# A change to a kernel

A Trainium2 kernel in Tile for eight cores. Each change is traced through the code before it is run; then its result is given, and at the end why.

## The inputs

From the reference program:

~~~python
D_MODEL = 1024
BATCH = 1
SEQ = 1024
DEPTH = 2
GRID_W = 64
CTX_LEN = 256
EPS = 1e-6
Q_BLOCK = 128
ROPE_THETA = 10000.0
F32 = jnp.float32
POOL_WINDOWS = (2, 4, 8, 16)
POOL_GROUP = D_MODEL // 8
POOL_WIDTH = POOL_GROUP * len(POOL_WINDOWS)
DIFF_HEADS = 4
DIFF_HEAD_DIM = 64
DIFF_V_DIM = 2 * DIFF_HEAD_DIM
DIFF_QK_WIDTH = DIFF_HEADS * 2 * DIFF_HEAD_DIM
DIFF_WIDTH = DIFF_HEADS * DIFF_V_DIM
AB_IN_WIDTH = POOL_WIDTH + 2 * DIFF_QK_WIDTH + DIFF_WIDTH
AB_OUT_WIDTH = POOL_WIDTH + DIFF_WIDTH
MLA_HEADS = 16
MLA_NOPE = 64
MLA_ROPE = 32
MLA_QK = MLA_NOPE + MLA_ROPE
MLA_V = 64
MLA_Q_RANK = 384
MLA_KV_RANK = 256
FFN_HIDDEN = -(-(8 * D_MODEL) // (3 * 256)) * 256
N_AB = (DEPTH + 1) // 2
N_MLA = DEPTH // 2
kernel_name = "hybrid_pool_diffattn_mla_prefix_dit"
~~~

The reference program's inputs, by name, type and shape, before any split over the cores:

~~~text
x: bfloat16 [1, 1024, 1024]
c: bfloat16 [1, 1024]
ctx: bfloat16 [1, 256, 1024]
c_ctx: bfloat16 [1024]
mod_w: bfloat16 [2, 1024, 6144]
mod_b: bfloat16 [2, 6144]
norm_mix_g: bfloat16 [2, 1024]
norm_ffn_g: bfloat16 [2, 1024]
ffn_w_gate: bfloat16 [2, 1024, 2816]
ffn_w_up: bfloat16 [2, 1024, 2816]
ffn_w_down: bfloat16 [2, 2816, 1024]
ab_w_in: bfloat16 [1, 1024, 2048]
ab_w_out: bfloat16 [1, 1024, 1024]
pool_w: bfloat16 [1, 4, 128, 128]
pool_scale: bfloat16 [1, 512]
diff_q_norm_g: bfloat16 [1, 64]
diff_k_norm_g: bfloat16 [1, 64]
diff_lam_q1: bfloat16 [1, 64]
diff_lam_k1: bfloat16 [1, 64]
diff_lam_q2: bfloat16 [1, 64]
diff_lam_k2: bfloat16 [1, 64]
diff_subln_g: bfloat16 [1, 128]
mla_w_dq: bfloat16 [1, 1024, 384]
mla_q_lat_g: bfloat16 [1, 384]
mla_w_uq: bfloat16 [1, 384, 1536]
mla_w_dkv: bfloat16 [1, 1024, 288]
mla_kv_lat_g: bfloat16 [1, 256]
mla_w_ukv: bfloat16 [1, 256, 2048]
mla_q_norm_g: bfloat16 [1, 96]
mla_k_norm_g: bfloat16 [1, 96]
mla_w_out: bfloat16 [1, 1024, 1024]
~~~

## The kernel

This version passes the check below. Parts that the changes do not touch are left out, as marked.

~~~python
import numpy as np
import concourse.bass as bass
from concourse import mybir
F32 = mybir.dt.float32
BF = mybir.dt.bfloat16
F16 = mybir.dt.float16
FR = mybir.dt.float32r
AF = mybir.ActivationFunctionType
OP = mybir.AluOpType
AX = mybir.AxisListType
ET = mybir.EngineType
P = 128
EPS = 1e-6
GROUPS = [list(range(8))]
KB = 1024
def input_shard_spec():
    return {}
def _rope_tables(n_freq):
    f = (10000.0 ** (-np.arange(n_freq, dtype=np.float32) / np.float32(n_freq))).astype(np.float32)
    t = np.arange(1024)
    ang = np.concatenate([(t // 64).astype(np.float32)[:, None] * f, (t % 64).astype(np.float32)[:, None] * f], -1)
    n = 2 * n_freq
    out = np.zeros((P, 2, 10, n), np.float32)
    out[:, 0, :2] = 1.0
    out[:, 0, 2:] = np.cos(ang).reshape(8, P, n).transpose(1, 0, 2)
    out[:, 1, 2:] = np.sin(ang).reshape(8, P, n).transpose(1, 0, 2)
    return out
# ... lines 28 to 31 left out
        def full(n):
            m = np.zeros((n, n), np.float32)
            for t in range(n):
                lo, hi = max(t - w // 2, 0), min(t - w // 2 + w, n)
                m[lo:hi, t] = 1.0 / (hi - lo)
                m[t, t] -= 1.0
            return m
# ... lines 39 to 45 left out
_SZ = {F32: 4, FR: 4, BF: 2, F16: 2}
class Arena:
    def __init__(self, pool, lo, hi):
        self.pool, self.lo, self.hi, self.cur = pool, lo, hi, lo
    def t(self, shape, dt, name, bufs=1):
        n = _SZ[dt]
        for s in shape[1:]:
            n *= s
        n = (n + 31) // 32 * 32
        assert self.cur + n * bufs <= self.hi, (name, self.cur, n * bufs, self.hi)
        off = self.cur
        self.cur += n * bufs
        if bufs == 1:
            return self.pool.tile(shape, dt, name=name, tag=name, offset=off, bufs=1)
        return [self.pool.tile(shape, dt, name=f"{name}_{i}", tag=f"{name}_{i}", offset=off + i * n, bufs=1) for i in range(bufs)]
def kernel(tc, ins, outs):
    nc = tc.nc
    V, A, G, T, SY = nc.vector, nc.scalar, nc.gpsimd, nc.tensor, nc.sync
    out = outs[0]
    def bc(ap, axis, n):
        u = ap.unsqueeze(axis)
        s = list(u.shape)
        s[axis] = n
        return u.to_broadcast(s)
    def allgather(pairs):
        with tc.collective(replica_groups=GROUPS, shared_outs=[d for d, _ in pairs], sems=1) as cc:
            (rv,) = cc.sems
            for d, s in pairs:
                cc.remote_dma_broadcast_einops(d, s, remote_sem=rv, repeat="R p f -> S p R f")
            cc.wait_inc(rv, 16 * len(pairs), acquire=[d for d, _ in pairs])
    def alltoall(dst, src):
        with tc.collective(replica_groups=GROUPS, shared_outs=[dst], sems=1) as cc:
            (rv,) = cc.sems
            cc.remote_dma_broadcast_einops(dst, src, remote_sem=rv, rearrange="R p S f -> S p R f")
            cc.wait_inc(rv, 16, acquire=[dst])
    def rsqrt(dst, src, scale, tmp):
        A.activation(tmp, src, AF.Ln, bias=epsc[0:src.shape[0], :], scale=scale)
        A.activation(dst, tmp, AF.Exp, scale=-0.5)
    def dep(a, b, sync=True):
        tc.add_manual_dep(a.ins, b.ins.name, mybir.DependencyInfo(
            mybir.DependencyClass.Sync if sync else mybir.DependencyClass.NoSync, mybir.DependencyReason.DATA), reason="order")
# ... lines 87 to 92 left out
    with ExitStack() as es:
# ... lines 94 to 96 left out
        def bank(i, shape, dt, name):
            return psp.tile(shape, dt, name=name, tag=f"b{i}", bufs=1)
        NRING, NG = 8, 11
        RING0, WD0, LW0, C0, TOP = 0, 64 * KB, 108 * KB, 137 * KB, 196 * KB
        A.preload_act_table_set("natural_log_exp_and_others")
        ident32 = pp.tile([P, P], F32, name="ident32")
        identb = pp.tile([P, P], BF, name="identb")
        ident16 = pp.tile([P, P], F16, name="ident16")
        onesr = pp.tile([P, P], FR, name="onesr")
        epsc = pp.tile([P, 1], F32, name="epsc")
        rowsA = pp.tile([48, P], BF, name="rowsA")
        rowsB = pp.tile([96, P], BF, name="rowsB")
# ... lines 109 to 118 left out
        vecA = pp.tile([P, 48], F32, name="vecA")
        vecB = pp.tile([P, 96], F32, name="vecB")
        mv = pp.tile([P, 8, 4], F16, name="mv")
        modl = [pp.tile([P, 48, 2], F32, name=f"mod{l}") for l in range(2)]
        G1 = [pp.tile([P, 8, 2], F32, name=f"G1_{l}") for l in range(2)]
        G2 = [pp.tile([P, 8, 2], F32, name=f"G2_{l}") for l in range(2)]
        neglam = pp.tile([P, 1], F32, name="neglam")
        sublng = pp.tile([P, 1], F32, name="sublng")
        hT = pp.tile([P, 8, 160], F32, name="hT")
        sh1 = pp.tile([P, 8, 2], F16, name="sh1")
        shF = [pp.tile([P, 8, 2], F16, name=f"shF{l}") for l in range(2)]
        brow = pp.tile([2, 672], F16, name="brow")
        brT = [pp.tile([2, 2, 512], F16, name="brT")]
        cbt = [pp.tile([P, 4, 2], F16, name=f"cbt{i}") for i in range(4)]
        msk = pp.tile([2, 160], F32, name="msk")
        lg = pp.tile([5, P], BF, name="lg")
        def wslice(w, lo, n):
            return w[:, bass.ds(lo, n)].rearrange("(k p) f -> p k f", p=P)
# ... lines 137 to 194 left out
        PQ = l0.t([P, 10, 320], F32, "PQ")
        qkn = l0.t([P, 10, 2, 65], F32, "qkn")
        UD = l0.t([P, 10, 2, 64], F16, "UD")
        VA = l0.t([P, 10, 129], F16, "VA")
        QT = l0.t([P, 1280], FR, "QT")
        KT = l0.t([P, 1280], FR, "KT")
# ... lines 201 to 210 left out
        def gated(d):
            if gate[0] is not None:
                dep(d, gate[0])
            if chain[0] is not None:
                dep(d, chain[0], False)
            if chain_on[0]:
                chain[0] = d
            return d
        def warm(n, bk, nm, after=None):
            pj = bank(bk, [P, 4, 128], F32, "warm" + nm)
            for i in range(n):
                w_ = T.matmul(pj[:], ident16[:], bc(ident16[:], 1, 4), start=True, stop=True)
                if after is not None and i == 0:
                    dep(w_, after)
        def mod_mms(pm, wm, parts):
            for hf in range(2):
                for q in range(8 * parts):
                    k, hl = q // parts, q % parts
                    T.matmul(pm[:, hf * 2:hf * 2 + 2], wm[:, k, hf * 128:(hf + 1) * 128], mv[:, k, hl * 2:hl * 2 + 2],
                             start=(q == 0), stop=(q == 8 * parts - 1))
        def rope_tab(i, hf):
            sl = slice(hf * 32, hf * 32 + 32)
            so = slice(32 - hf * 32, 64 - hf * 32)
            V.tensor_tensor(tC[:, :, i, sl], rope0[:, 0], bc(growf[:, i, sl], 1, 10), OP.mult)
            G.tensor_tensor(tS[:, :, i, sl], rope0[:, 1], bc((ngrow if hf == 0 else growf)[:, i, so], 1, 10), OP.mult)
        pj_ = {}
        def proj_mm(t, bk, ks):
            if t not in pj_:
                pj_[t] = bank(bk, [P, 512], F32, f"pj{t}")
            for k in ks:
                st_ = aCc[:, k, t * 128:(t + 1) * 128] if t < 2 else aL[k // 4][:, t - 2, k % 4, :]
                T.matmul(pj_[t][:, 0:320], st_, wall[:, k, :], start=(k == 0), stop=(k == 7))
        def proj_ev(t, eng=None):
            if eng is V:
                return V.tensor_copy(PQ[:, t], pj_[t][:, 0:320])
            return A.activation(PQ[:, t], pj_[t][:, 0:320], AF.Copy)
        def rope_a(g, n):
            s = slice(2 * g, 2 * g + 2)
            sq, t1, t2 = sq_[n % 2], t1_[n % 2], t2_[n % 2]
            A.activation(sq[:], PQ[:, s, 0:128], AF.Square)
            src_ = PQ[:, s, 0:128].rearrange("p t (b d) -> p t b d", b=2)
            G.tensor_tensor(t2[:, :, :, 0:32], src_[:, :, :, 32:64], tS[:, s, :, 0:32], OP.mult)
            G.tensor_tensor(t2[:, :, :, 32:64], src_[:, :, :, 0:32], tS[:, s, :, 32:64], OP.mult)
            V.tensor_tensor(t1[:], PQ[:, s, 0:128], tC[:, s].rearrange("p t b d -> p t (b d)"), OP.mult)
            return V.reduce_sum(ssq[:, s], sq[:].rearrange("p t (b d) -> p t b d", b=2), axis=AX.X)
        def rope_b(g, n):
            s = slice(2 * g, 2 * g + 2)
            t1, t2 = t1_[n % 2], t2_[n % 2]
            rsqrt(ssq[:, s], ssq[:, s], 1.0 / 64, lnq[:, s])
            V.tensor_tensor(t1[:], t1[:], t2[:].rearrange("p t b d -> p t (b d)"), OP.add)
            V.tensor_tensor(qkn[:, s, :, 0:64], t1[:].rearrange("p t (b d) -> p t b d", b=2), bc(ssq[:, s], 3, 64), OP.mult)
        def uv(g):
            s = slice(2 * g, 2 * g + 2)
            G.tensor_copy(VA[:, s, 0:128], PQ[:, s, 192:320])
            G.tensor_copy(UD[:, s], bc(PQ[:, s, 128:192], 2, 2))
        def tr_pair(g, n):
            pt = bank(6 + n % 2, [P, 2, 2, 128], F32, f"ptq{g}")
            for b in range(2):
                for i in range(2):
                    T.transpose(out=pt[0:65, b, i, :], in_=qkn[:, 2 * g + i, b, :], identity=ident32[:])
            A.activation(KT[0:65, g * 256:(g + 1) * 256], pt[0:65, 1].rearrange("p a b -> p (a b)"), AF.Copy)
            if n % 2:
                V.tensor_copy(QT[0:65, g * 256:(g + 1) * 256], pt[0:65, 0].rearrange("p a b -> p (a b)"))
            else:
                A.activation(QT[0:65, g * 256:(g + 1) * 256], pt[0:65, 0].rearrange("p a b -> p (a b)"), AF.Copy)
# ... lines 276 to 387 left out
        PT_ = wdA.t([P, 10, 256], F16, "PT", bufs=2)
# ... lines 389 to 402 left out
        def load_gu(l, c, part=None):
            if part == 1:
                gated(SY.dma_start(out=wu_t[l, c][:], in_=ins["ffn_w_up"][l, :, c * 256:(c + 1) * 256].rearrange("(k p) f -> p k f", p=P)))
                return
            o = RING0 + (c % NRING) * 8 * KB
            g_ = big.tile([P, 8, 256], BF, name=f"wg{l}_{c}", tag=f"wg{l}_{c}", offset=o, bufs=1)
            u_ = big.tile([P, 8, 256], BF, name=f"wu{l}_{c}", tag=f"wu{l}_{c}", offset=o + 4 * KB, bufs=1)
            gated(SY.dma_start(out=g_[:], in_=ins["ffn_w_gate"][l, :, c * 256:(c + 1) * 256].rearrange("(k p) f -> p k f", p=P)))
            if part is None:
                gated(SY.dma_start(out=u_[:], in_=ins["ffn_w_up"][l, :, c * 256:(c + 1) * 256].rearrange("(k p) f -> p k f", p=P)))
            wg_t[l, c], wu_t[l, c] = g_, u_
# ... lines 414 to 421 left out
        def l1_latent_loads():
            gated(SY.dma_start(out=wdkv[:], in_=ins["mla_w_dkv"][0].rearrange("(k p) f -> p k f", p=P)))
            gated(SY.dma_start(out=wdq[:], in_=ins["mla_w_dq"][0].rearrange("(k p) f -> p k f", p=P)))
            gated(SY.dma_start(out=wukv[:], in_=wslice(ins["mla_w_ukv"][0], pid * 256, 256)))
            gated(SY.dma_start(out=wuq[:], in_=wslice(ins["mla_w_uq"][0], pid * 192, 192)))
            gated(SY.dma_start(out=lg[0:2, :], in_=ins["mla_kv_lat_g"][0].rearrange("(k p) -> k p", p=P)))
            gated(SY.dma_start(out=lg[2:5, :], in_=ins["mla_q_lat_g"][0].rearrange("(k p) -> k p", p=P)))
# ... lines 429 to 444 left out
        def mod_blocks(bs):
            if bs[0] == 0:
                anch["pm"] = bank(5, [P, 5, 4], F32, "pmx")
            pm = anch["pm"]
            for b in bs:
                mod_mms(pm[:, b], wmx[:, b], 1)
            if bs[-1] == 4:
                anch["pool"] = V.tensor_copy(msx[:].rearrange("p (b f) -> p b f", b=5), pm[:])
# ... lines 453 to 479 left out
        def nk(u):
            return 2 if u == 0 else 10
        def max_pieces(n, after=None):
# ... lines 483 to 489 left out
                    def f(qi=qi, t=t, c=c, nch=nch):
                        w = min(512, w_all - c * 512)
                        sn = bank(sncnt[0] % 3, [P, 512], F32, f"sn{sncnt[0]}")
                        sncnt[0] += 1
                        T.matmul(sn[:, 0:w], QT[:, t * 128:(t + 1) * 128], KT[:, c * 512:c * 512 + w], start=True, stop=True)
                        mxt = mx_[(2 * n + qi) % 3]
                        r_ = V.reduce_max(mxt[:, c:c + 1], sn[:, 0:w], axis=AX.X)
                        if after is not None:
                            dep(r_, after)
                        if c == nch - 1:
                            V.reduce_max(mn_[n % 3][:, qi, 64:65], mxt[:, 0:nch], axis=AX.X, negate=True)
                    out_.append(f)
            return out_
        def max_tr(n):
            u = units[n]
            pm = bank(6, [P, 2, 128], F32, f"pmn{n}")
            for qi in range(2):
                T.transpose(out=pm[0:65, qi, :], in_=mn_[n % 3][:, qi, :], identity=ident32[:])
            A.activation(QT[64:65, u * 256:(u + 1) * 256], pm[64:65].rearrange("p a b -> p (a b)"), AF.Copy)
        def st_group(n, g):
            u = units[n]
            st = bank(3 + stcnt[0] % 2, [P, 2, 256], F32, f"st{stcnt[0]}")
            stcnt[0] += 1
            for j in range(2):
                i = 2 * g + j
                T.matmul(st[:, j, :], KT[:, i * 128:(i + 1) * 128], QT[:, u * 256:(u + 1) * 256], start=True, stop=True)
            return A.activation(PT_[n % 2][:, 2 * g:2 * g + 2, :], st[:], AF.Exp)
# ... lines 517 to 522 left out
                    def f(qi=qi, i=i):
                        T.matmul(po[:, qi, 0:129], PT_[n % 2][:, i, qi * 128:(qi + 1) * 128], VA[:, i, :], start=(i == 0), stop=(i == nk(u) - 1))
                    out_.append(f)
            def fin():
                V.reciprocal(rc_[n % 2][:].unsqueeze(2), po[:, :, 128:129])
                V.tensor_tensor(on_[n % 2][:], po[:, :, 0:128], bc(rc_[n % 2][:], 2, 128), OP.mult)
            def tr():
                pt = bank(6, [P, 2, 128], F16, f"pto{n}")
                for qi in range(2):
                    T.transpose(out=pt[:, qi, :], in_=on_[n % 2][:, qi, :], identity=ident16[:])
                if u == 0:
                    A.activation(osend[:, :, 128:160], pt[:].rearrange("p t (s f) -> p (t s) f", s=4), AF.Copy)
                else:
                    A.activation(osend[:, 2 * u - 2:2 * u, 0:128], pt[:], AF.Copy)
            return out_, fin, tr
        pw_ = {}
        def wo_mm(ms, ks):
            for m in ms:
                if m // 3 not in pw_:
                    pw_[m // 3] = bank(m // 3, [P, 3, 160], F32, f"pwo{m // 3}")
            for k in ks:
                for m in ms:
                    w_ = T.matmul(pw_[m // 3][:, m % 3, :], wo[:, k, m * 128:(m + 1) * 128], mix[:, k, :], start=(k == 0 and m % 3 == 0),
                                  stop=(k == 7), skip_group_check=True)
            return w_
# ... lines 548 to 553 left out
            def mm(i):
                if i == 0:
                    t[0] = bank(bks[0], [P, 4, 2], F32, "c" + nm)
                w_, j, wd_ = tl[i]
                for k in range(8):
                    l_ = T.matmul(t[0][0:wd_, i, 0:nv], w_[:, k, j:j + wd_], col[:, k, 0:nv], start=(k == 0), stop=(k == 7))
                if i == n - 1:
                    full = n if wd_ == 128 else n - 1
                    V.tensor_copy(cb_[:, 0:full, 0:nv], t[0][:, 0:full, 0:nv])
                    if full < n:
                        V.tensor_copy(cb_[0:wd_, full, 0:nv], t[0][0:wd_, full, 0:nv])
                return l_
            def row():
                pr = bank(bks[1], [2, 512], F32, nm)
                for i, (_, _, wd_) in enumerate(tl):
                    T.matmul(pr[0:nv, i * 128:i * 128 + wd_], cb_[0:wd_, i, 0:nv], ident16[0:wd_, 0:wd_], start=True, stop=True)
                m = (n - 1) * 128 + tl[-1][2]
                V.tensor_copy(dst[:, off:off + m], pr[0:nv, 0:m])
            return [lambda i=i: mm(i) for i in range(n)] + [row]
        brF = {0: brT[0], 1: brT[0][0:1]}
        def ffn_bias(l, c, bks):
            return row_bias(f"pfb{l}_{c}", bks, 2 if l == 0 else 1, shF[l], (wg_t[l, c], wu_t[l, c]), brF[l][:, c], 0)
        def spread(ops, n):
            for _ in range(min(n, len(ops))):
                ops.pop(0)()
        def ffn_tiles(l, NT, ar):
            t = {}
            t["fT"] = ar.t([P, 8, NT], F16, f"fT{l}")
            t["hid"] = ar.t([P, 22, NT], F16, f"hid{l}")
            return t
        wd_t = {}
        stt = {}
        def load_wd(l, b):
            w_ = big.tile([P, 22, 256], BF, name=f"wd{l}_{b}", tag=f"wd{l}_{b}", offset=WD0 + b * 11 * KB, bufs=1)
            for q in range(2):
                gated(SY.dma_start(out=w_[:, q * 11:(q + 1) * 11], in_=ins["ffn_w_down"][l, q * 1408:(q + 1) * 1408, b * 256:(b + 1) * 256].rearrange("(k p) f -> p k f", p=P)))
            wd_t[l, b] = w_
        def ffn(l, NT, ar, tt, residual, started, after_gu, pre_block, after_block):
# ... lines 592 to 606 left out
            def gu_banks(c):
                bg, bu = (((1, 3), (2, 4), (5, 6)) if l else ((3, 4), (0, 1), (5, 6)))[c % 3]
                pgu[c] = (bank(bg, [P, 2, NT], F32, f"pg{l}_{c}"), bank(bu, [P, 2, NT], F32, f"pu{l}_{c}"))
            ORD = [0, 3, 6, 1, 4, 7, 2, 5]
            def gu_k(c, k, src, fin):
                for w_, p_ in zip((wg_t[l, c], wu_t[l, c]), pgu[c]):
                    for i in range(2):
                        T.matmul(p_[:, i, :], w_[:, k, i * 128:(i + 1) * 128], src[:, k, :], start=(k == ORD[0] and i == 0), stop=(fin and k == ORD[7]),
                                 skip_group_check=True)
            def first(k):
                if k == ORD[0]:
                    gu_banks(0)
                T.matmul(pss[:, 0:NT], onesr[:], hsq[:, k], start=(k == ORD[0]), stop=(k == ORD[7]))
                gu_k(0, k, hGf, False)
            LAG = 3
# ... lines 622 to 702 left out
        def l1_loads():
# ... lines 704 to 713 left out
            wo1 = st1["wo1"] = big.tile([P, 8, 1024], BF, name="wo1", tag="wo1", offset=LW0, bufs=1)
# ... lines 715 to 745 left out
        def l1_lat():
            lgT, wukf, wuqf = st1["lgT"], st1["wukf"], st1["wuqf"]
            plg = bank(7, [P, 512], BF, "plg")
            T.transpose(out=plg[:, 0:5], in_=lg[:, :], identity=identb[0:5, 0:5])
            V.tensor_copy(lgT[:], plg[:, 0:5])
            st1["row"]()
            for i in range(2):
                G.tensor_scalar(st1["wukf"][:, i], wukv[:, i], lgT[:, i:i + 1], None, op0=OP.mult)
            for i in range(3):
                G.tensor_scalar(st1["wuqf"][:, i], wuq[:, i], lgT[:, 2 + i:3 + i], None, op0=OP.mult)
        def l1_down_banks():
            st1["pss"] = bank(0, [P, 512], F32, "pss1")
            st1["pc"] = bank(1, [P, 2, 160], F32, "pc")
            st1["pkr"] = bank(2, [P, 512], F32, "pkr")
            st1["pq"] = bank(3, [P, 3, 128], F32, "pq")
        def l1_scale(ar, m):
            hG, hsq = st1["hG"], st1["hsq1"][m]
            V.tensor_scalar(hG[:, m, 0:128], hT[:, m, 0:128], G1[1][:, m, 0:1], None, op0=OP.mult)
            V.tensor_scalar(hG[:, m, 128:160], hT[:, m, 128:160], G1[1][:, m, 1:2], None, op0=OP.mult)
            A.activation(hsq[:], hT[:, m], AF.Square)
        def l1_down(ar, m):
            hG, hsq = st1["hG"], st1["hsq1"][m]
            if m == 0:
                l1_down_banks()
            T.matmul(st1["pss"][:, 0:160], onesr[:], hsq[:], start=(m == 0), stop=(m == 7))
            for i in range(2):
                T.matmul(st1["pc"][:, i, :], wdkv[:, m, i * 128:(i + 1) * 128], hG[:, m, :], start=(m == 0 and i == 0), stop=False, skip_group_check=True)
            T.matmul(st1["pkr"][0:32, 0:160], wdkv[:, m, 256:288], hG[:, m, :], start=(m == 0), stop=False, skip_group_check=True)
            for i in range(3):
                T.matmul(st1["pq"][:, i, :], wdq[:, m, i * 128:(i + 1) * 128], hG[:, m, 0:128], start=(m == 0 and i == 0), stop=False, skip_group_check=True)
# ... lines 776 to 808 left out
            def res(m):
                wo_mm([m], range(4, 8))
                p_ = pw_[m // 3][:, m % 3, :]
                V.scalar_tensor_tensor(hT[:, m, 0:128], p_[:, 0:128], modl[0][:, 16 + m, 0:1], xTo[:, m, 0:128], op0=OP.mult, op1=OP.add)
                V.scalar_tensor_tensor(hT[:, m, 128:160], p_[:, 128:160], modl[0][:, 16 + m, 1:2], xTo[:, m, 128:160], op0=OP.mult, op1=OP.add)
            ffn(0, 160, ar0, f0t, res, l1_loads, l1_lat, l1_scale, l1_down)
        NU = len(units)
# ... lines 816 to 900 left out
        with tc.manual_schedule(engines={ET.PE}):
# ... lines 902 to 924 left out
            KN = cb.t([P, 10, 2, 97], F16, "KN")
            QN = cb.t([P, 8, 2, 97], F16, "QN")
# ... lines 927 to 957 left out
        def ctile(t, c):
            if t < 2:
                return cctx[:, c].rearrange("p r f -> p (r f)")[:, t * 128:(t + 1) * 128]
            return cv[:, t - 2, c, 0:128]
        def krtile(t):
            if t < 2:
                return krctx[:].rearrange("p r f -> p (r f)")[:, t * 128:(t + 1) * 128]
            return krall[:, t - 2, 0:128]
# ... lines 966 to 972 left out
        def sskp(g):
            return ssk[0][:, 2 * g:2 * g + 2] if g < 3 else ssk[1][:, 2 * g - 6:2 * g - 4]
        def k_rs(i):
            s = slice(0, 6) if i == 0 else slice(6, 10)
            V.tensor_tensor(ssk[i][:], ssk[i][:], bc(ssr[:, s], 2, 2), OP.add)
            rsqrt(ssk[i][:], ssk[i][:], 1.0 / 96, lnk[i][:])
            G.tensor_tensor(KN[:, s, 0, 64:96], kr1[:, s], bc(ssk[i][:, :, 0], 2, 32), OP.mult)
        def k_rope1(i):
            s = slice(0, 6) if i == 0 else slice(6, 10)
            V.tensor_tensor(KN[:, s, 1, 64:96], kr1[:, s], bc(ssk[i][:, :, 1], 2, 32), OP.mult)
# ... lines 983 to 990 left out
        def k_mm(g, n):
            pk = bank(n, [P, 2, 256], F32, f"pk{g}")
            for i in range(2):
                t = 2 * g + i
                for c in range(2):
                    T.matmul(pk[:, i, :], ctile(t, c), wukf[:, c, :], start=(c == 0), stop=(c == 1))
            pkv[g] = pk[:].rearrange("p t (h d) -> p t h d", h=2)
        def k_sq(g, n):
            A.activation(ksq_[n % 3][:], pkv[g][:, :, :, 0:64], AF.Square)
            V.reduce_sum(sskp(g), ksq_[n % 3][:], axis=AX.X)
        def k_va(g):
            A.activation(VA1[:, 2 * g:2 * g + 2, :, 0:64], pkv[g][:, :, :, 64:128], AF.Copy)
        def k_n(g):
            s = slice(2 * g, 2 * g + 2)
            V.tensor_tensor(KN[:, s, :, 0:64], pkv[g][:, :, :, 0:64], bc(sskp(g), 3, 64), OP.mult)
        def k_tr(g, n):
            ptk[g] = bank(6 - n % 2, [P, 4, 128], F16, f"ptk{g}")
            for i in range(2):
                for h in range(2):
                    T.transpose(out=ptk[g][0:97, h * 2 + i, :], in_=KN[:, 2 * g + i, h, :], identity=ident16[:])
        def k_ev(g, eng):
            dst, src = KT1[0:97, :, g * 256:(g + 1) * 256], ptk[g][0:97].rearrange("p (h t) f -> p h (t f)", h=2)
            if eng is V:
                V.tensor_scalar(dst, src, gcol[:, 0:1], None, op0=OP.mult)
            else:
                A.activation(dst, src, AF.Copy, scale=gcol[:, 0:1])
        qv = qall[:].rearrange("p r (i f) -> p r i f", i=3)
        def q_mm(g, bk):
            pq2 = bank(bk, [P, 2, 256], F32, f"pq2{g}")
            for i in range(2):
                for c in range(3):
                    T.matmul(pq2[:, i, 0:192], qv[:, 2 * g + i, c, :], wuqf[:, c, :], start=(c == 0), stop=(c == 2))
            pq4[g] = pq2[:, :, 0:192].rearrange("p t (h d) -> p t h d", h=2)
        def q_sq(g):
            s = slice(2 * g, 2 * g + 2)
            qs2, qb, qt = qs2_[g % 2], qb_[g % 2], qt_[g % 2]
            A.activation(qb[:], pq4[g], AF.Copy)
            qg = A.activation(qs2[:], pq4[g], AF.Square)
            st1.setdefault("qgate", qg)
            G.tensor_tensor(qt[:, 0], qb[:, :, :, 64:96], bc(tCq[:, s], 2, 2), OP.mult)
            G.tensor_tensor(qt[:, 1, :, :, 0:16], qb[:, :, :, 80:96], bc(tSq[:, s, 0:16], 2, 2), OP.mult)
            G.tensor_tensor(qt[:, 1, :, :, 16:32], qb[:, :, :, 64:80], bc(tSq[:, s, 16:32], 2, 2), OP.mult)
            G.tensor_tensor(qt[:, 0], qt[:, 0], qt[:, 1], OP.add)
        def q_red(g):
            s = slice(2 * g, 2 * g + 2)
            r_ = V.reduce_sum(ssQ[:, s], qs2_[g % 2][:], axis=AX.X)
            if lm[1] is not None:
                dep(r_, lm[1], False)
            rsqrt(ssQ[:, s], ssQ[:, s], 1.0 / 96, lnQ[:, s])
        def q_n(g):
            s = slice(2 * g, 2 * g + 2)
            e = V if g < 2 else G
            e.tensor_tensor(QN[:, s, :, 0:64], qb_[g % 2][:, :, :, 0:64], bc(ssQ[:, s], 3, 64), OP.mult)
            e.tensor_tensor(QN[:, s, :, 64:96], qt_[g % 2][:, 0], bc(ssQ[:, s], 3, 32), OP.mult)
        def q_tr(g, bk=6):
            pt = bank(bk, [P, 4, 128], F16, f"ptq1{g}")
            for i in range(2):
                for h in range(2):
                    T.transpose(out=pt[0:97, h * 2 + i, :], in_=QN[:, 2 * g + i, h, :], identity=ident16[:])
            A.activation(QT1[0:97, :, g * 256:(g + 1) * 256], pt[0:97].rearrange("p (h t) f -> p h (t f)", h=2), AF.Copy)
        def q_rest(g):
            q_mm(g, 7)
            q_sq(g)
            q_red(g)
            q_n(g)
        with tc.manual_schedule(engines={ET.PE, ET.Activation, ET.DVE, ET.Pool}):
            warm(6, 4, "k", qo)
            A.activation(krctx[:], krall[:, :, 128:160], AF.Copy)
            V.tensor_copy(cctx[:], cv[:, :, :, 128:160].rearrange("p r i f -> p i r f"))
            pk2 = bank(5, [P, 10, 32], F32, "pk2")
            k_mm(1, 0)
            for t in [2, 3, 4, 5, 6, 7, 8, 9, 0, 1]:
                T.matmul(pk2[:, t, :], krtile(t), ident16[0:32, 0:32], start=True, stop=True)
            k_mm(2, 1)
            k_mm(0, 2)
            k_mm(3, 3)
            k_mm(4, 4)
            q_mm(0, 7)
            warm(6, 6, "l")
            k_sq(1, 0)
            A.activation(krs[:], pk2[:], AF.Square)
            A.activation(krt[:], pk2[:], AF.Copy)
            V.reduce_sum(ssr[:], krs[:], axis=AX.X)
            G.tensor_tensor(kr2[:, :, 0:16], krt[:, :, 16:32], tSk[:, :, 0:16], OP.mult)
            G.tensor_tensor(kr2[:, :, 16:32], krt[:, :, 0:16], tSk[:, :, 16:32], OP.mult)
            k_sq(2, 1)
            V.tensor_tensor(kr1[:], krt[:], tCk[:], OP.mult)
            k_sq(0, 2)
            V.tensor_tensor(kr1[:], kr1[:], kr2[:], OP.add)
            k_rs(0)
            k_n(1)
            k_sq(3, 0)
            k_rope1(0)
            k_sq(4, 1)
            q_sq(0)
            k_n(2)
            k_n(0)
            k_tr(1, 0)
            k_ev(1, A)
            k_tr(2, 1)
            warm(3, 7, "n2")
            k_rs(1)
            k_ev(2, V)
            k_va(1)
            q_red(0)
            warm(2, 7, "n0")
            k_tr(0, 2)
            k_ev(0, A)
            k_n(3)
            k_rope1(1)
            k_n(4)
            warm(1, 7, "n1")
            k_tr(3, 3)
            k_ev(3, A)
            q_n(0)
            k_va(2)
            k_tr(4, 4)
            k_ev(4, V)
            warm(1, 7, "n3")
            q_tr(0, 5)
            k_va(0)
            warm(2, 7, "n4")
            k_va(3)
            k_va(4)
        gate[0] = st1["qgate"]
        for c in range(NRING):
            load_gu(1, c)
        for b in range(4):
            load_wd(1, b)
        at = Arena(big, C0, C0 + 20 * KB)
        osend1 = at.t([P, 8, 128], F16, "osend1")
        orecv1 = at.t([P, 8, 128], F16, "orecv1")
        PT1 = at.t([P, 10, 2, 128], F16, "PT1", bufs=2)
        mx1 = at.t([P, 2, 3], F32, "mx1", bufs=3)
        on1 = at.t([P, 2, 64], F16, "on1", bufs=2)
        rc1 = at.t([P, 2], F32, "rc1", bufs=2)
        cnt = [0, 0]
        def mx_pieces(t):
            out_ = []
            for h in range(2):
                for c in range(2):
                    def f(h=h, c=c):
                        sn = bank(cnt[0] % 3, [P, 512], F32, f"s1n{cnt[0]}")
                        cnt[0] += 1
                        T.matmul(sn[:], QT1[:, h, t * 128:(t + 1) * 128], KT1[:, h, c * 512:(c + 1) * 512], start=True, stop=True)
                        r_ = V.reduce_max(mx1[t % 3][:, h, c:c + 1], sn[:], axis=AX.X)
                        if lm[0] is not None:
                            dep(r_, lm[0], False)
                            lm[0] = None
                    out_.append(f)
            def f2():
                sn = bank(cnt[0] % 3, [P, 2, 256], F32, f"s1n{cnt[0]}")
                cnt[0] += 1
                for h in range(2):
                    T.matmul(sn[:, h, :], QT1[:, h, t * 128:(t + 1) * 128], KT1[:, h, 1024:1280], start=True, stop=True)
                V.reduce_max(mx1[t % 3][:, :, 2:3], sn[:], axis=AX.X)
                lm[0] = lm[1] = V.reduce_max(mn1[t % 3][:, :, 96:97], mx1[t % 3][:], axis=AX.X, negate=True)
            out_.append(f2)
            return out_
        def mx_tr(t):
            pm = bank(6, [P, 2, 128], F16, f"p1mn{t}")
            for h in range(2):
                T.transpose(out=pm[0:97, h, :], in_=mn1[t % 3][:, h, :], identity=ident16[:])
            A.activation(QT1[96:97, :, t * 128:(t + 1) * 128], pm[96:97], AF.Copy)
        def st1_group(t, g):
            st = bank(3 + cnt[1] % 2, [P, 2, 2, 128], F32, f"s1t{cnt[1]}")
            cnt[1] += 1
            for j in range(2):
                for h in range(2):
                    i = 2 * g + j
                    T.matmul(st[:, j, h, :], KT1[:, h, i * 128:(i + 1) * 128], QT1[:, h, t * 128:(t + 1) * 128], start=True, stop=True)
            A.activation(PT1[t % 2][:, 2 * g:2 * g + 2], st[:], AF.Exp)
        def pv1_pieces(t):
            po = bank(5, [P, 2, 256], F32, f"p1o{t}")
            out_ = []
            for h in range(2):
                for i in range(10):
                    def f(h=h, i=i):
                        T.matmul(po[:, h, 0:65], PT1[t % 2][:, i, h, :], VA1[:, i, h, :], start=(i == 0), stop=(i == 9))
                    out_.append(f)
            def fin():
                V.reciprocal(rc1[t % 2][:].unsqueeze(2), po[:, :, 64:65])
                for h in range(2):
                    A.activation(on1[t % 2][:, h], po[:, h, 0:64], AF.Copy, scale=rc1[t % 2][:, h:h + 1])
            def tr():
                pt = bank(7, [P, 128], F16, f"p1to{t}")
                T.transpose(out=pt[:], in_=on1[t % 2][:].rearrange("p h d -> p (h d)"), identity=ident16[:])
                A.activation(osend1[:, t, :], pt[:], AF.Copy)
            return out_, fin, tr
        fo = {}
        def finish_block(ar, m):
            gi, h = m // 2, m % 2
            if h == 0:
                fo[gi] = (bank(7 if gi % 2 else 0, [P, 256], F32, f"pfo{gi}"), ar.t([P, 256], BF, f"fo{gi}"), ar.t([P, 8, 256], BF, f"fr{gi}"))
            po, f_, fr = fo[gi]
            hs = slice(h * 128, h * 128 + 128)
            T.transpose(out=po[:, hs], in_=hT[:, m, 0:128], identity=ident32[:])
            if gi == 3:
                A.activation(f_[:, hs], po[:, hs], AF.Copy)
            elif h == 1:
                A.activation(f_[:], po[:], AF.Copy)
            if m == 1:
                allgather([(fr[:], f_[:])])
                store(0)
            elif m == 7:
                with tc.collective(replica_groups=GROUPS, shared_outs=[fo[i][2][:] for i in (1, 2, 3)], sems=3) as cc:
                    rv = cc.sems
                    def send(i):
                        cc.remote_dma_broadcast_einops(fo[i][2][:], fo[i][1][:], remote_sem=rv[i - 1], repeat="R p f -> S p R f")
                    send(1)
                    send(2)
                    cc.wait_inc(rv[0], 16, acquire=[fo[1][2][:]])
                    send(3)
                    for i in (2, 3):
                        cc.wait_inc(rv[i - 1], 16, acquire=[fo[i][2][:]])
                for i in (1, 2, 3):
                    store(i)
        def store(g):
            return SY.dma_start(out=out[0, :, g * 256:g * 256 + 256].rearrange("(r p) f -> p r f", p=P), in_=fo[g][2][:])
        def after_attn1():
            ar1 = Arena(big, C0 + 4 * KB, TOP)
            f1t = ffn_tiles(1, 128, ar1)
            spread(bops1, 99)
            spread(bops2, 99)
            def res(m):
                p_ = bank((6, 5, 7)[m // 3], [P, 128], F32, f"pw1{m}")
                for k in range(8):
                    T.matmul(p_[:], st1["wo1"][:, k, m * 128:(m + 1) * 128], orecv1[:, k, :], start=(k == 0), stop=(k == 7))
                V.scalar_tensor_tensor(hT[:, m, 0:128], p_[:], modl[1][:, 16 + m, 0:1], hT[:, m, 0:128], op0=OP.mult, op1=OP.add)
            ffn(1, 128, ar1, f1t, res, lambda: None, lambda: None, lambda ar, m: None, finish_block)
        with tc.manual_schedule(engines={ET.PE}):
            for n, f in enumerate(mx_pieces(0)):
                f()
            bops1, bops2, started1 = [], [], []
            mq = [f for t in range(1, 8) for f in mx_pieces(t)]
            q_rest(1)
            for _ in range(2):
                mq.pop(0)()
            warm(3, 4, "f")
            mx_tr(0)
            warm(2, 4, "h")
            prev = ptr = None
            for t in range(8):
                pv, fin, tr = prev if prev else ([], None, None)
                for g in range(5):
                    st1_group(t, g)
                    if (t, g) in ((0, 2), (1, 4), (3, 4)):
                        q_tr(1 + (t + 1) // 2)
                    if (t, g) in ((0, 4), (2, 3)):
                        q_rest(2 + t // 2)
                    if not mq and not started1:
                        started1.append(1)
                        b0_, b1_ = ffn_bias(1, 0, (0, 1)), ffn_bias(1, 1, (2, 0))
                        bops1 += b0_[:-1]
                        bops2 += b1_[0:1] + b0_[-1:] + b1_[1:]
                    spread(bops1, 1)
                    if g == 3 and t + 1 < 8:
                        mx_tr(t + 1)
                    if g == 2 and ptr:
                        ptr()
                    for _ in range(min(5, len(pv))):
                        pv.pop(0)()
                    if fin and not pv:
                        fin()
                        fin = None
                    for _ in range(2 if t == 0 and g > 1 else 1):
                        if mq:
                            mq.pop(0)()
                ptr = tr
                prev = pv1_pieces(t)
            pv, fin, tr = prev
            for f in pv:
                f()
            ptr()
            fin()
            tr()
            alltoall(orecv1[:], osend1[:])
            after_attn1()
~~~

## The check

Each version is built for the chip and then run in the instruction-level simulator with its race detector on. The run must end, and the outputs must be finite and agree with the reference within bounds. A version can fail by a data race, a semaphore race, a deadlock, NaN or inf, wrong values, a read of memory that it has not written, or a refusal by the build. The simulator fills memory that was never written with NaN and refuses most reads of bytes that still belong to an earlier tile. Tile gives a tile its slot at its first write; tiles of one tag take their slots in the order in which the code first writes them, while other ready work may be reordered; a deadlock over slots is found when the kernel is built.

## Change 1, to the kernel above

~~~diff
--- before.py
+++ after.py
@@ -1234,10 +1234,10 @@
                 pv, fin, tr = prev if prev else ([], None, None)
                 for g in range(5):
                     st1_group(t, g)
-                    if (t, g) in ((0, 2), (1, 4), (3, 4)):
+                    if (t, g) in ((0, 2), (1, 4), (2, 4)):
                         q_tr(1 + (t + 1) // 2)
-                    if (t, g) in ((0, 4), (2, 3)):
-                        q_rest(2 + t // 2)
+                    if (t, g) in ((0, 4), (1, 3)):
+                        q_rest(2 + (t + 1) // 2)
                     if not mq and not started1:
                         started1.append(1)
                         b0_, b1_ = ffn_bias(1, 0, (0, 1)), ffn_bias(1, 1, (2, 0))
~~~

### Trace

1. Hunk by hunk.
 - First pair: the third trigger of `q_tr(1 + (t + 1) // 2)` moves from (3, 4) to (2, 4). It touches bank 6, `QN` and `QT1` columns.
 - Second pair: the second trigger of `q_rest` moves from (2, 3) to (1, 3), and its argument changes from `2 + t // 2` to `2 + (t + 1) // 2`. It touches bank 7, `qb_`, `qs2_`, `qt_`, `ssQ` and `QN`.

2. `q_rest` indices. Before: (0,4) gives 2 and (2,3) gives 2 + 1 = 3. After: (0,4) gives 2 + 1//2 = 2 and (1,3) gives 2 + 2//2 = 3. Groups 2 and 3 are still each computed once; with `q_mm(0, 7)`, `q_sq(0)`, `q_red(0)`, `q_n(0)` and `q_rest(1)` all four groups reach `QN`. This argument was adapted correctly.

3. Does the earlier `q_rest(3)` clobber anything? It uses parity 1 of `qb_`, `qs2_` and `qt_`, last used by group 1. `q_n(1)` was issued inside `q_rest(1)`, before the t loop, so the reuse is an ordinary WAR dependency that Tile tracks. `QN[:, 6:8]` is disjoint from group 2's `QN[:, 4:6]`.

4. Bank 7 around (1,3). `pq22` is first written at (0,4) and read by the two activations of `q_sq(2)`; `pq23` follows at (1,3). The other bank 7 user in this loop is `p1to{t}` in `tr()`. `ptr` is None through t=0 and t=1, and `tr` of tile 0 first runs at (2,2). The order of first writes is therefore pq22, pq23, p1to0, and each release depends on ACT reads of the earlier tile. No cycle appears. `dep(r_, lm[1], False)` points to an already issued reduce, so it points backward.

5. `q_tr` indices, with the unchanged expression `1 + (t + 1) // 2`.
 - (0,2): 1 + 1//2 = 1.
 - (1,4): 1 + 2//2 = 2.
 - Old (3,4): 1 + 4//2 = 3.
 - New (2,4): 1 + 3//2 = 1 + 1 = 2.
 So after the change the calls are `q_tr(0, 5)`, `q_tr(1)`, `q_tr(2)`, `q_tr(2)`. `q_tr(3)` is never called.

6. Is the second `q_tr(2)` itself harmful? It rewrites `QT1[0:97, :, 512:768]` from the unchanged `QN[:, 4:6]`, the same values. Row 96 for tiles 4 and 5 is reset too, but `mx_tr(4)` comes at (3,3) and `mx_tr(5)` at (4,3), both later than (2,4). The numbers survive. It also asks for a second tile named `ptq12` in tag b6; whether a repeated name matters is not shown, so nothing rests on it.

7. Who else writes `QT1` columns 768:1024? The printed writers are `q_tr`, by `QT1[0:97, :, g * 256:(g + 1) * 256]`, and `mx_tr`, by `QT1[96:97, :, t * 128:(t + 1) * 128]`. For g=3 the first never runs. `mx_tr(6)` and `mx_tr(7)` fill row 96 only. Rows 0 to 95 of those columns have no printed writer. The allocation and any initial fill of `QT1` are left out.

8. First reader. `mq` holds 5 pieces for each of tiles 1 to 7, 35 in all. Two are popped before the loop; t=0 pops 1+1+2+2+2 = 8, making 10 (tiles 1 and 2). t=1 pops tile 3, t=2 tile 4, t=3 tile 5. At (4,0) the pop is the first piece of tile 6: `T.matmul(sn[:], QT1[:, h, t * 128:(t + 1) * 128], ...)` with columns 768:896. In the passing code `q_tr(3)` at (3,4) comes just before this. Now nothing printed has filled rows 0 to 95. Later, `st1_group(6, g)` and `st1_group(7, g)` read the same missing columns.

9. What form does this take? The bytes under that part of `QT1` are either never written or left by an earlier occupant of the region; the simulator fills the former with NaN and refuses the latter. Only if the unseen lines wrote those bytes of `QT1`, as a complete clearing would, would it turn into finite wrong values for tiles 6 and 7. Such a clearing is not needed where `q_tr` fills whole columns of rows 0 to 96.

10. Weighing. The moved `q_rest` closes in steps 2 to 4, and the repeated `q_tr(2)` is harmless in value. The missing `q_tr(3)` holds on every schedule: the index expression was fitted to t=3 and yields 2 at t=2. Expected first failure: the tile 6 max matmul reads `QT1` columns that were never written. Wrong values come second, if the tile was cleared.

Verdict before the run: it reads memory that it has not written, or goes out of bounds (chance of passing: 2 in 100).

### Result

The version read memory that it had not written, or went out of bounds.

~~~text
concourse.bass_interp.WorkerFailure: Worker process crashed during simulation: 1 (exit code 1), 2 (exit code 1), 3 (exit code 1), 4 (exit code 1), 5 (exit code 1), 6 (exit code 1), 7 (exit code 1), 8 (exit code 1)
Worker 1 raised RuntimeError: Attempt to read data for sbuf tensor QT1_2305 (id: 205) accessed memory that's potentially conflicting with
- KT_204 (line 59, id: 79)
(The other workers' errors are in this exception's `raised`, and on stderr.)
~~~

## Trying a fix

Steps 5, 7 and 8 already found this fault: q_tr(3) never runs. The message's QT1_2305 (id: 205) is the tile whose columns 768:1024 it should fill, and KT_204 (id: 79, its line 59) is the earlier occupant whose bytes are still there, the second form in step 9.

~~~diff
--- before.py
+++ after.py
@@ -1236,5 +1236,5 @@
                     st1_group(t, g)
                     if (t, g) in ((0, 2), (1, 4), (2, 4)):
-                        q_tr(1 + (t + 1) // 2)
+                        q_tr(1 + t)
                     if (t, g) in ((0, 4), (1, 3)):
                         q_rest(2 + (t + 1) // 2)
~~~

With 1 + t the triggers (0, 2), (1, 4) and (2, 4) give groups 1, 2 and 3, each once. q_rest(3) at (1, 3) fills QN[:, 6:8] before q_tr(3), and tile 6 is first read at (4, 0). Row 96 of tiles 6 and 7 is written later by mx_tr. Bank 6 gets q_tr(3) after mx_tr(3), whose evacuation is already issued, so no cycle is expected. The earlier q_rest(3) on bank 7 remains the small risk. Chance of passing: 91 in 100.

The patched version passed the check.

The run confirms that `q_tr(1 + t)` gives groups 1, 2 and 3 at (0, 2), (1, 4) and (2, 4), and that the earlier `q_rest(3)` brings no cycle; the patched version was not run on a chip. The patch cures the fault by filling the missing columns. It keeps both moved triggers and adds no ordering edge. Putting the trigger (3, 4) back would also bring back `q_tr(3)`, but it would undo that half of the change. The two pairs of changed lines were not run separately.

## Why change 1 failed

The rule that decides the case is the check's own: the simulator refuses most reads of bytes that still belong to an earlier tile, this one among them. Before the change, the trigger (3, 4) gave 1 + 4 // 2 = 3, so `q_tr(3)` filled the columns just before the first tile 6 piece at (4, 0).

A chip would be expected to give wrong values (not run): the code leaves stale bytes as the queries of tiles 6 and 7, and they enter both the maxima and `st1_group`.

The trace in hindsight. The forecast of the trace was right. Step 5 decided it by evaluating the unchanged index expression at the new trigger; step 8's count of 35 pieces, 2 + 8 + 5 + 5 + 5 popped before (4, 0), recounts correctly. Step 9 left two forms open because the allocation of `QT1` is left out. The first result settles this: the bytes were an earlier occupant's, and they had not been cleared under the name `QT1`. Step 6 left the repeated name `ptq12` open; the failing run shows that the build accepted it, since simulation began. The patched version no longer repeats the name, and its pass bears out steps 2 to 4 on the moved `q_rest`.

To carry over. When a call's trigger indices move and its argument is computed from those indices, evaluate the argument at every new trigger and check that the calls still cover every group, each after its inputs are written and before that group's first reader. A repeated call need not be a fault in itself, but it can show that another group was dropped.
